# A change to a kernel

A Trainium2 kernel in raw Bass. Each change is traced through the code before it is run; then its result is given, and at the end why.

## The inputs

From the reference program:

~~~python
D_MODEL = 1024
BATCH = 1
SEQ = 256
DEPTH = 2
GRID_W = 64
CTX_LEN = 256
N_BRANCH = 4
BRANCH_WIDTH = 256
POOL_WIDTH = 256
POOL_GROUPS = 4
POOL_GROUP_DIM = POOL_WIDTH // POOL_GROUPS
POOL_WINDOWS = (2, 4, 8, 16)
NA_HEADS = 4
NA_HEAD_DIM = 64
NA_WIDTH = NA_HEADS * NA_HEAD_DIM
NA_ROWS = 8
NA_COLS = 16
DIFF_HEADS = 4
DIFF_HEAD_DIM = 32
DIFF_QK_WIDTH = DIFF_HEADS * 2 * DIFF_HEAD_DIM
DIFF_V_WIDTH = DIFF_HEADS * 2 * DIFF_HEAD_DIM
MLA_HEADS = 4
MLA_NOPE_DIM = 64
MLA_ROPE_DIM = 32
MLA_V_DIM = 64
MLA_Q_RANK = 256
MLA_KV_RANK = 128
FFN_HIDDEN = 2816
N_ADA = 9
ROPE_BASE = 10000.0
Q_BLOCK = 128
NORM_EPS = 1e-6
NEG_INF = -1e30
MIX_SPLITS = (POOL_WIDTH, NA_WIDTH, NA_WIDTH, NA_WIDTH, DIFF_QK_WIDTH, DIFF_QK_WIDTH, DIFF_V_WIDTH, MLA_Q_RANK, MLA_KV_RANK, MLA_ROPE_DIM, N_BRANCH * D_MODEL)
MIX_IN_WIDTH = sum(MIX_SPLITS)
kernel_name = 'hybrid_pool_na_diff_mla_dit_block'
~~~

The reference program's inputs, by name, type and shape:

~~~text
x: float32 [1, 256, 1024]
c: float32 [1, 1024]
ctx: float32 [1, 256, 1024]
c_ctx: float32 [1024]
ada_w: float32 [2, 1024, 9216]
ada_b: float32 [2, 9216]
norm_g: float32 [2, 3, 1024]
ffn_w_in: float32 [2, 2, 1024, 5632]
ffn_w_out: float32 [2, 2, 2816, 1024]
mix_w_in: float32 [2, 1024, 6304]
pool_w: float32 [2, 4, 64, 64]
pool_scale: float32 [2, 256]
na_rpb: float32 [2, 4, 15, 31]
diff_lambda: float32 [2, 4, 32]
diff_subln_g: float32 [2, 64]
mla_q_norm_g: float32 [2, 256]
mla_kv_norm_g: float32 [2, 128]
mla_w_qb: float32 [2, 256, 384]
mla_w_kvb: float32 [2, 128, 512]
branch_w_out: float32 [2, 4, 256, 1024]
mix_w_out: float32 [2, 1024, 1024]
final_norm_g: float32 [1024]
~~~

## The kernel

This version passes the check below. Parts that the changes do not touch are left out, as marked.

~~~python
from contextlib import ExitStack
import numpy as np
import concourse.bass as bass
from concourse import mybir
F32 = mybir.dt.float32
F32R = mybir.dt.float32r
ALU = mybir.AluOpType
ACT = mybir.ActivationFunctionType
AX_X = mybir.AxisListType.X
P = 128
D = 1024
KT = D // P
LAT = 256
CTX = 256
TOK = LAT + CTX
DEPTH = 2
# ... lines 17 to 22 left out
GRID_ROWS = LAT // GRID_W
RPB_USED = 2 * GRID_ROWS - 1
POOL_WINDOWS = (2, 4, 8, 16)
ROT = 32
ROPE_STEPS = 3 * (5 + 4)
POOL_TILES = (2, 5, 7)
LAM_INIT = [0.8 - 0.6 * float(np.exp(-0.3 * l)) for l in range(DEPTH)]
# ... lines 30 to 46 left out
ROTATED = [("dq", 0), ("dq", 1), ("dk", 0), ("dk", 1), ("kr", 0)]
# ... lines 48 to 52 left out
ADA_GROUP = 256
ADA_GROUPS = 3 * D // ADA_GROUP
ADA_SLOTS = 2 * ADA_GROUPS
ADA_ROWS = 4
def mixing_stages():
    def gates(br, half):
        return [("gate", br, 4 * half + n) for n in range(4)]
# ... lines 60 to 100 left out
def host_constants():
    t = np.arange(LAT)
    pos = np.stack([t // GRID_W, t % GRID_W]).astype(np.float32)
    half, quarter = ROT // 2, ROT // 4
    inv = (np.float32(10000.0) ** (-np.arange(0, half, 2, dtype=np.float32) / np.float32(half))).astype(np.float32)
    cos = np.zeros((P, LAT), np.float32)
    sin = np.zeros((P, LAT), np.float32)
    perm = np.zeros((P, P), np.float32)
    for f in range(P):
        a, r = (f % ROT) // half, f % half
# ... lines 111 to 117 left out
    blocks = np.kron(np.eye(2), np.ones((64, 64))).astype(np.float32)
    ones = np.ones((P, P), np.float32)
# ... lines 120 to 124 left out
    return np.concatenate([cos, sin, perm, ident, blocks, ones, mask, pair], axis=1)
def pool_matrices():
    out = np.zeros((LAT, 4, LAT), np.float32)
    for g, w in enumerate(POOL_WINDOWS):
        for i in range(LAT):
            lo, hi = max(i - w // 2, 0), min(i - w // 2 + w, LAT)
            out[lo:hi, g, i] += np.float32(1.0) / np.float32(hi - lo)
            out[i, g, i] -= 1.0
    return np.ascontiguousarray(out.reshape(2, P, 4, LAT).transpose(1, 2, 0, 3))
# ... lines 134 to 138 left out
def build(nc, stack, t):
# ... lines 140 to 156 left out
    tab = sb("tab", [P, 2 * LAT + 4 * P + GRID_W + 2])
    cos, sin = tab[:, 0:LAT], tab[:, LAT:2 * LAT]
    perm, ident, blocks, ones = [tab[:, 2 * LAT + n * P:2 * LAT + (n + 1) * P] for n in range(4)]
    mask = tab[:, 2 * LAT + 4 * P:2 * LAT + 4 * P + GRID_W]
    pair = tab[0:ADA_ROWS, 2 * LAT + 4 * P + GRID_W:]
# ... lines 162 to 178 left out
    y_h = view("y_h", 26, 2, F32R)
    y_l = view("y_l", 28, 2, F32R)
    m_h = view("m_h", 0, 8, F32R)
    m_l = view("m_l", 8, 8, F32R)
    def unit(n):
        return arena[:, n, :]
    def token_major(what):
        u = tok_unit[what]
        return arena[:, u:u + 2, :].rearrange("p a (t c) -> p (a t) c", c=256)
    x_tok = arena[:, 0:8, :].rearrange("p (t a) n -> p t (a n)", t=4)
    out_tok = arena[:, 0:4, :].rearrange("p (t a) n -> p t (a n)", t=2)
    rows = arena[:, 8, :].rearrange("p (a n) -> p a n", a=4)
    lam_row = arena[0:1, 9, :]
    norm_tmp = [unit(40 + n) for n in range(4)]
    pool_mat = arena[:, 32:36, :].rearrange("p g (t n) -> p g t n", t=2)
    pooled = arena[:, 36:38, :]
    y = arena[:, U_Y:U_Y + 2, :]
    tanh_buf = [unit(38 + n) for n in range(4)]
    mtmp = [unit(42), unit(43)]
    ada_rows = [unit(40)[0:ADA_ROWS, 0:ADA_GROUP]] + [rstd[0:ADA_ROWS, 0:ADA_GROUP]] * (3 * DEPTH - 1)
    w_qb = silu.rearrange("p a n -> p (a n)")[:, 0:768].rearrange("p (k n) -> p k n", k=2)
    w_kvb = prod[:, 0, :]
    w_pool = prod[:, 1, 0:256].rearrange("p (g n) -> p g n", g=2)
# ... lines 202 to 208 stand in the diff
        return cols[:, l * P + sub * 24:l * P + sub * 24 + 24]
    def norm_g_cols(l, sub):
        return cols[:, 72 + (l * 3 + sub) * KT:72 + (l * 3 + sub + 1) * KT]
    final_g = cols[:, 120:128]
    cond_cols = cols[:, P + 72:P + 88]
    def pool_scale_col(l, p):
        return cols[:, P + 88 + 2 * l + p:P + 89 + 2 * l + p]
    def q_g_col(l, p):
        return cols[:, P + 92 + 2 * l + p:P + 93 + 2 * l + p]
    def kv_g_col(l):
        return cols[:, P + 96 + l:P + 97 + l]
    def subln_col(l):
        return cols[:, P + 98 + l:P + 99 + l]
    eps_col = small[:, 0:1]
    subln_g = [small[:, 1 + l:2 + l] for l in range(DEPTH)]
    neg_lam = [small[:, 3 + l:4 + l] for l in range(DEPTH)]
    def neg_max(comp):
        return small[:, 8 + comp % 8:9 + comp % 8]
    def exp_bias(comp):
        return small[:, 16 + comp % 8:17 + comp % 8]
    def exp_sum(comp):
        return small[:, 24 + comp % 8:25 + comp % 8]
# ... lines 231 to 234 left out
    def rstd_count(q, half):
        return sum(len(halves(tokens(j // 3, j % 3))) for j in range(q)) + half + 1
# ... lines 237 to 241 left out
    def norm_tmp_final(k):
        return unit(8 + k // 2)[:, k % 2 * LAT:(k % 2 + 1) * LAT]
# ... lines 244 to 250 left out
    lam_step, lam_exp, lam_bc, lam_ready = sem("lam_step"), sem("lam_exp"), sem("lam_bc"), sem("lam_ready")
    ada_rows_copied = sem("ada_rows_copied")
    ada_cols_ready, mod_step, mods_ready, gates_ready = [sem(n) for n in ("ada_cols_ready", "mod_step", "mods_ready", "gates_ready")]
# ... lines 254 to 261 left out
    pooled_t, pooled_ready, pool_y_t, y_pool_ready = sem("pooled_t"), sem("pooled_ready"), sem("pool_y_t"), sem("y_pool_ready")
    msq_ready, msum_ready, mstd_ready, mrstd_ready, mnorm_ready = [sem(n) for n in ("msq_ready", "msum_ready", "mstd_ready", "mrstd_ready", "mnorm_ready")]
    rot_ready, rope_step = sem("rot_ready"), sem("rope_step")
    mla_t, mla_ready, kr_spread, mrot_ready = [sem(n) for n in ("mla_t", "mla_ready", "kr_spread", "mrot_ready")]
    score_ready, biased, max_step, max_ready = [sem(n) for n in ("score_ready", "biased", "max_step", "max_ready")]
    exp_ready, inv_step, probs_ready = [sem(n) for n in ("exp_ready", "inv_step", "probs_ready")]
# ... lines 268 to 274 left out
    def tokens(l, sub):
        return LAT if (l, sub) == (DEPTH - 1, 2) else TOK
    def query_tokens(l):
        return TOK if l < DEPTH - 1 else LAT
    def halves(n):
        return [(0, slice(0, LAT)), (1, slice(LAT, TOK))][:n // LAT]
    units = [attention_units(l) for l in range(DEPTH)]
    unit0 = [0, len(units[0])]
    comp_at, n_comps = {}, 0
    for l in range(DEPTH):
        for n, u in enumerate(units[l]):
            k = 2 if u[0] == DIFF_BR else 1
            comp_at[l, n] = list(range(n_comps, n_comps + k))
            n_comps += k
    unit_of_comp = {cc: unit0[l] + n for (l, n), v in comp_at.items() for cc in v}
# ... lines 290 to 298 left out
    def stage_events(l, k):
# ... lines 300 to 307 left out
            return 5 if l < DEPTH - 1 or item[0] == "proj" else 3
        def follows(m):
            return m > 0 and events[-1][0] == "item" and (items[m][0] == "branch" or (
                items[m][0] == "ada" and m + 1 < len(items) and items[m + 1][0] == "branch" and items[m - 1][0] == "gate"))
        total, spent = sum(cost(it) for it in items), 0
        done = 0
        events = []
        for n in range(len(us) + 1):
            if n < len(us):
                events.append(("unit", us[n]))
            while done < len(items) and (n == len(us) or follows(done) or (spent + cost(items[done]) / 2) * (len(us) + 1) <= (n + 1) * total):
                events.append(("item", slot + done, items[done]))
                spent += cost(items[done])
                done += 1
        if us:
            events.append(("close",))
        first_item = next(m for m, e in enumerate(events) if e[0] == "item")
        if k == 0:
            events[first_item + 1:first_item + 1] = [("pool_y",)]
        elif k == 1:
            events.insert(events.index(("unit", us[2])), ("split",))
            events.insert(events.index(("unit", us[1])), ("subnorm_end",))
            events.insert(first_item, ("subnorm",))
        elif k > 1:
            events[0:0] = [("split",)]
        return events
    def bank_uses(l):
        uses, tanhs, gates, projs = {}, 32 * l, 32 * l, PROJ_ALL * l + PROJ_SLOTS
        order = 0
        for k in range(len(stages)):
            for e in stage_events(l, k):
                if e[0] == "pool_y":
                    for p in range(2):
                        uses["pool_y", p] = (order, y_pool_ready, l + 1)
                        order += 1
                elif e[0] == "subnorm":
                    for p in range(2):
                        uses["subnorm", p] = (order, dstd_ready, 2 * l + p + 1)
                        order += 1
                elif e[0] == "item" and e[2][0] == "gate":
                    tanhs += 1
                    uses[e[2]] = (order, tanh_ready, tanhs)
                    order += 1
                elif e[0] == "item" and e[2][0] == "proj":
                    projs += 1
                    uses[e[2]] = (order, proj_ready, projs)
                    order += 1
                elif e[0] == "item" and e[2][0] == "branch":
                    for n in range(4):
                        gates += 1
                        uses["branch", e[2][1], 4 * e[2][2] + n] = (order, gated, gates)
                        order += 1
# ... lines 360 to 388 left out
    def _(sp):
# ... lines 390 to 412 left out
        for l in range(DEPTH):
            for sub in range(3):
# ... lines 415 to 417 left out
                if sub != 1:
# ... lines 419 to 426 left out
                    per = out_slots(l, sub)
                    def load_out(i, b=b, w_out=w_out, ada=ada, per=per, ada_col=ada_col):
                        for c in range(4):
                            for part, (k0, kn) in enumerate(OUT_PARTS):
                                s = per * c + part * (per // 3)
                                if per == 6:
# ... lines 433 to 436 left out
                                load(b, i, 4 * per, s, lambda col: w_out[:, k0:k0 + kn, bass.ds(col, P)],
# ... lines 438 to 471 left out
    def _(pool):
        pool.dma_start(lam_row[:, 0:256], t["diff_lambda"].rearrange("l q d -> (l q d)").rearrange("(a n) -> a n", a=1)).then_inc(lam_loaded, 16)
# ... lines 474 to 491 left out
        for l in range(DEPTH):
# ... lines 493 to 511 left out
            for hd in range(4):
                for b in range(2):
                    pool.tensor_tensor(bias[:, hd, b], bias[:, hd, b],
                                       mask.unsqueeze(1).to_broadcast([P, GRID_ROWS, GRID_W]), ALU.add).then_inc(bias_ready, 1)
            n = query_tokens(l)
            for br in range(1, 4):
                for c in range(KT):
# ... lines 519 to 522 left out
                    pool.tensor_tensor(acc, acc, mtmp[c % 2][:, 0:n], ALU.add).then_inc(macc_ready, 1)
            norm(3 * l + 2, tokens(l, 2))
    @block.tensor
    def _(pe):
# ... lines 527 to 541 left out
        def slot_products(b, i, body_slots, s, dst, mh, ml, kt=KT, first=True, last=True):
            at = (b + s) % RING
            pe.wait_ge(w_lo_ready, i * body_slots + (b + s + 1))
            for k in range(kt):
                mm = three_passes(dst, w_hi[:, at, k, :], w_lo[:, at, k, :], mh(k), ml(k),
                                  first and k == 0, last and k == kt - 1)
            mm.then_inc(w_used, 1)
        def ada_slot(b, i, body_slots, s, bank, part):
            at = (b + s) % RING
            pe.wait_ge(w_lo_ready, i * body_slots + (b + s + 1))
            hi, lo = wide(w_hi, at, 4), wide(w_lo, at, 4)
            for k in range(4):
                pe.matmul(ps[0:ADA_ROWS, bank, 0:ADA_GROUP], s4[:, 4 * part + k, :], lo[:, k, :], start=(part == 0 and k == 0), stop=False)
                mm = pe.matmul(ps[0:ADA_ROWS, bank, 0:ADA_GROUP], s4[:, 4 * part + k, :], hi[:, k, :], start=False, stop=(part == 1 and k == 3))
            mm.then_inc(w_used, 1)
        def ada_columns(q, i, group, bank, per=6):
            pe.wait_ge(ada_rows_copied, i * per + (q * ADA_GROUPS + group + 1))
            for n in range(2):
                mm = pe.matmul(ps[:, bank, bass.ds(i * (4 * per) + (ADA_GROUP + 4 * group + 2 * n), 2)],
                               ada_rows[q][:, n * P:(n + 1) * P], pair, start=True, stop=True)
            return mm
        def norm_sum(q, n):
            pe.wait_ge(ssq_ready, KT * (q + 1))
            pe.matmul(ps[:, SUM_BANK, 0:n], ones, ssq[:, 0:n], start=True, stop=True).then_inc(sums_ready, 1)
        def first_slots(q, b, banks, n):
            for k in range(KT):
                pe.wait_ge(xl_ready, q * KT + k + 1)
                for s in range(2):
# ... lines 570 to 572 left out
                    mm = three_passes(ps[:, banks[s], 0:n], w_hi[:, at, k, :], w_lo[:, at, k, :],
                                      xh[:, k, 0:n], xl[:, k, 0:n], k == 0, k == KT - 1)
                    if k == KT - 1:
                        mm.then_inc(w_used, 1)
        def ffn_phase(l, sub, f):
# ... lines 578 to 594 left out
            per = out_slots(l, sub)
            def out_body(i):
                for c in range(4):
                    if not (isinstance(i, int) and i == 0):
                        pe.wait_ge(h_ready, i * 4 + ((u - 1) * KT + c - 3))
                    for part, (k0, kn) in enumerate(OUT_PARTS):
                        s = per * c + part * (per // 3)
                        if per == 6:
# ... lines 603 to 605 left out
                            if j % 2 == 0 and j > 0:
                                ada_columns(3 * l + sub + 1, i, j // 2 - 1, 0)
                            ada_slot(b, i, 24, s, 0, j % 2)
# ... lines 609 to 611 left out
                        slot_products(b, i, 4 * per, s, ps[:, 4 + c, 0:n],
                                      lambda k: hid_h[:, k0 + k, 0:n], lambda k: hid_l[:, k0 + k, 0:n],
                                      kn, part == 0, part == 2)
                if per == 6 and c == 3:
                    mm = ada_columns(3 * l + sub + 1, i, 5, 0)
                    if i == 1:
                        mm.then_inc(ada_cols_ready, 1)
            for i in range(2):
                out_body(i)
        def project(l, slot, what, banks):
# ... lines 622 to 628 left out
            per = n // P // 2
            for tt in range(n // P):
                dst, tokens_of = ps[:, banks[tt // per], tt % per * 256:(tt % per + 1) * 256], slice(tt * P, (tt + 1) * P)
                for k in range(KT):
                    mm = three_passes(dst, xh[:, k, tokens_of], xl[:, k, tokens_of],
                                      w_hi[:, at:at + 2, k, :], w_lo[:, at:at + 2, k, :], k == 0, k == KT - 1)
            mm.then_inc(w_used, 2)
# ... lines 636 to 653 left out
        def latent_sums(l, n):
            pe.wait_ge(msq_ready, 3 * l + 3)
            pe.matmul(ps[:, 0, 0:n], ones, unit(U_P)[:, 0:n], start=True, stop=False)
            pe.matmul(ps[:, 0, 0:n], ones, unit(U_P + 1)[:, 0:n], start=False, stop=True)
            pe.matmul(ps[:, 1, :], ones, unit(U_P + 2), start=True, stop=True).then_inc(msum_ready, 1)
        def latent_queries(l, n):
            pe.wait_ge(mnorm_ready, l + 1)
            pe.wait_ge(mix_loaded, 32 * (l + 1))
            for hd in range(4):
                for k in range(2):
                    mm = pe.matmul(ps[0:96, 2 + hd, 0:n], w_qb[:, k, hd * 96:(hd + 1) * 96],
                                   unit(feat["qa", k])[:, 0:n], start=(k == 0), stop=(k == 1))
                mm.then_inc(mla_t, 1)
        def latent_keys_values(l):
            for hd in range(4):
                if hd >= 2:
                    pe.wait_ge(mla_ready, 10 * l + hd - 1)
                pe.matmul(ps[0:64, hd, :], w_kvb[:, hd * P:hd * P + 64], unit(feat["kva", 0]),
                          start=True, stop=True).then_inc(mla_t, 1)
            w_v = w_kvb.rearrange("p (h c) -> p h c", h=4)[:, :, 64:P]
            for tt in range(4):
                if tt % 2 == 0:
                    pe.wait_ge(mla_ready, 10 * l + 3 + tt // 2)
                mm = pe.matmul(ps[:, 4 + tt // 2, tt % 2 * 256:tt % 2 * 256 + 256],
                               unit(feat["kva", 0])[:, tt * P:(tt + 1) * P], w_v, start=True, stop=True)
                if tt % 2:
                    mm.then_inc(mla_t, 1)
        def rotations(l):
            pe.wait_ge(mla_ready, 10 * (l + 1))
            for n, key in enumerate(ROTATED):
                mm = pe.matmul(ps[:, n // 2, n % 2 * LAT:(n % 2 + 1) * LAT], perm, unit(feat[key])[:, 0:LAT], start=True, stop=True)
                if n % 2 or n == 4:
                    mm.then_inc(rot_ready, 1)
            for hd in range(4):
                mm = pe.matmul(ps[64:96, 3 + hd // 2, hd % 2 * LAT:(hd % 2 + 1) * LAT], perm[64:96, 64:96],
                               unit(MQ + hd)[64:96, 0:LAT], start=True, stop=True)
                if hd % 2:
# ... lines 691 to 709 stand in the diff
                q0 = (LAT if is_ctx else 0) + b * P
                k0 = LAT if is_ctx else 0
                for j, cc in enumerate(comp_at[l, n]):
                    if cc >= S_BANKS:
                        pe.wait_ge(exp_ready, cc - S_BANKS + 1)
                    if br == DIFF_BR:
                        r, rn, qt, kt = hd % 2 * 64 + j * 32, 32, feat["dq", hd // 2], feat["dk", hd // 2]
                    elif br == NA_BR:
                        r, rn, qt, kt = hd % 2 * 64, 64, feat["nq", hd // 2], feat["nk", hd // 2]
                    else:
                        r, rn, qt, kt = 0, 96, MQ + hd, MK + hd
                    pe.matmul(ps[:, cc % S_BANKS, 0:TOK - k0], unit(qt)[r:r + rn, q0:q0 + P],
                              unit(kt)[r:r + rn, k0:TOK], start=True, stop=True).then_inc(score_ready, 1)
            def transposes(n):
                u = unit0[l] + n
                _, _, _, is_ctx = us[n]
                pe.wait_ge(probs_ready, u + 1)
                if u >= 1:
                    pe.wait_ge(probs_t_copied, u)
                src = unit(U_P + comp_at[l, n][0] % 4)
                for kt in range(2 if is_ctx else 4):
                    mm = pe.transpose(ps[:, PT_BANK, kt * P:(kt + 1) * P], src[:, kt * P:(kt + 1) * P], ident)
                mm.then_inc(probs_t, 1)
            def values(n):
# ... lines 734 to 741 left out
                for kt in range(kts):
                    mm = pe.matmul(ps[r:r + 64, O_BANK, 0:256],
                                   vals[:, (2 if is_ctx else 0) + kt, hd * 64:(hd + 1) * 64], pt[:, kt, :],
                                   start=(kt == 0), stop=(kt == kts - 1))
                mm.then_inc(attn_t, 1)
            nt = query_tokens(l)
            def item(slot, it):
                if it[0] == "ada":
                    if it[1] % 2 == 0 and it[1] > 0:
                        ada_columns(3 * l + 2, 0, it[1] // 2 - 1, ada_bank(1))
                    ada_slot(slot, 0, 0, 0, ada_bank(1), it[1] % 2)
                elif it[0] == "branch":
                    at, br = slot % RING, it[1]
                    pe.wait_ge(w_lo_ready, slot + 1)
                    pe.wait_ge(y_l_ready, 4 * l + branch_order.index(br) + 1)
                    for c in range(4):
                        key = ("branch", br, 4 * it[2] + c)
                        bank_free(pe, l, key)
                        for k in range(2):
                            mm = three_passes(ps[:, stream_bank(l, key), 0:nt], w_hi[:, at, 4 * k + c, :], w_lo[:, at, 4 * k + c, :],
                                              y_h[:, k, 0:nt], y_l[:, k, 0:nt], k == 0, k == 1)
                        mm.then_inc(branch_t if c < 3 else w_used, 1)
                else:
                    bank_free(pe, l, it)
                    if it[0] == "proj":
                        what, c, _ = PROJ_NA[it[1]]
                        if what not in TOKEN_MAJOR:
                            project(l, slot, what, (stream_bank(l, it),))
                        elif c == 1:
                            project(l, slot, what, (stream_bank(l, ("proj", it[1] - 1)), stream_bank(l, it)))
                    else:
                        slot_products(slot, 0, 0, 0, ps[:, stream_bank(l, it), 0:nt], lambda k: xh[:, k, 0:nt], lambda k: xl[:, k, 0:nt])
            nt = query_tokens(l)
            for k in range(len(stages)):
# ... lines 776 to 783 stand in the diff
                        if n + 2 < len(us):
                            scores(n + 2)
                        transposes(n)
                        if n % 2 == 0 and n > mine[0]:
                            values(n - 1)
                    elif e[0] == "item":
                        item(e[1], e[2])
                    elif e[0] == "close":
                        values(mine[-1])
                    elif e[0] == "pool_y":
                        for p in range(2):
                            bank_free(pe, l, ("pool_y", p))
                            mm = pe.matmul(ps[:, stream_bank(l, ("pool_y", p)), 0:nt], w_pool[:, p, :], pooled[:, p, 0:nt], start=True, stop=True)
                        mm.then_inc(pool_y_t, 1)
                    elif e[0] == "subnorm":
                        for p in range(2):
                            bank_free(pe, l, ("subnorm", p))
                            pe.wait_ge(dsq_ready, 2 * l + p + 1)
                            pe.matmul(ps[:, stream_bank(l, ("subnorm", p)), 0:nt], blocks, sq[:, p, 0:nt],
                                      start=True, stop=True).then_inc(dsum_ready, 1)
            ada_columns(3 * l + 2, 0, ADA_GROUPS - 1, ada_bank(1)).then_inc(ada_cols_ready, 1)
            b = base[l, 1, "mixout"]
            u = update_index(l, 1)
            for i in range(2):
                for s in range(4):
                    at = (b + s) % RING
                    if i > 0:
                        pe.wait_ge(h_ready, (u - 1) * KT + i * 4 + s - 3)
                    else:
                        pe.wait_ge(gated, 32 * (l + 1))
                    pe.wait_ge(w_lo_ready, b + 4 * i + s + 1)
                    for k in range(KT):
                        if i == 0 and s == 0:
                            pe.wait_ge(m_l_ready, l * KT + k + 1)
                        mm = three_passes(ps[:, 4 + s, 0:nt], w_hi[:, at, k, :], w_lo[:, at, k, :],
                                          m_h[:, k, 0:nt], m_l[:, k, 0:nt], k == 0, k == KT - 1)
                    mm.then_inc(w_used, 1)
        for k in range(4):
            transpose_input(k)
# ... lines 823 to 831 stand in the diff
        first_ada(1)
# ... lines 833 to 841 stand in the diff
                    norm_sum(3 * l + sub, tokens(l, sub))
                if sub != 1:
                    ffn_phase(l, sub, 2 * l + sub // 2)
                else:
                    proj_phase(l)
                    mixing_phase(l)
        norm_sum(3 * DEPTH, LAT)
        for tt in range(2):
            for k in range(KT):
                pe.wait_ge(fin_ready, k + 1)
                mm = pe.transpose(ps[:, 2 * tt + k // 4, k % 4 * P:(k % 4 + 1) * P], norm_tmp_final(k)[:, tt * P:(tt + 1) * P], ident)
                if k % 4 == 3:
                    mm.then_inc(fin_t, 1)
    @block.scalar
    def _(act):
        def split(b, i, body_slots, s):
            at = (b + s + AHEAD) % RING
            act.wait_ge(w_loaded[at], i * (body_slots // RING * 16) + 16 * ((b + s + AHEAD) // RING + 1))
            if not (isinstance(i, int) and i * body_slots + b + s + AHEAD < RING):
                act.wait_ge(w_used, i * body_slots + (b + s + AHEAD - RING + 1))
            if rotary_slot(b, i, s):
                act.copy(four(w_hi, at), four_of(raw, at)).then_inc(w_hi_ready, 1)
                return
            act.copy(w_hi[:, at], raw[:, at]).then_inc(w_hi_ready, 1)
# ... lines 866 to 886 left out
        for half in range(2):
            act.dma_start(rows[98:100, 1, half * 64:half * 64 + 64], t["diff_subln_g"]).then_inc(rows_loaded, 16)
# ... lines 889 to 891 left out
        act.copy(s4[:, :, 0:2].rearrange("p k w -> p w k"), sc[:, :, :]).then_inc(s4_ready, 1)
        def input_tile(k):
            act.wait_ge(xt_ready, k + 1)
            act.copy(h[:, k, :], ps[:, k % 4, :]).then_inc(xt_copied, 1)
# ... lines 896 to 899 left out
        def copy_ada_rows(q, used, bank):
            act.wait_ge(w_used, used)
            act.copy(ada_rows[q], ps[0:ADA_ROWS, bank, 0:ADA_GROUP]).then_inc(ada_rows_copied, 1)
# ... lines 903 to 913 left out
        def ffn_phase(l, sub, f):
            n = tokens(l, sub)
            b = base[l, sub, "in"]
            def body(i):
                for p in range(2):
# ... lines 919 to 925 left out
                    act.copy(hid_h[:, bass.ds(i * 2 + p, 1), 0:n].rearrange("p a n -> p (a n)"), prod[:, p, 0:n]).then_inc(hid_h_ready, 1)
# ... lines 927 to 931 left out
            per = out_slots(l, sub)
            def out_body(i):
                for c in range(4):
                    for part in range(per):
                        maybe_split(b, i, 4 * per, per * c + part)
                        if per == 6 and part % 2 == 1 and (3 * c + part // 2) % 2 == 1:
                            copy_ada_rows(u, i * 24 + (b + per * c + part), 0)
                    squares(u, i, 4, c, n)
            steps(act, 2, 12, out_body, peel=(l, sub) == (DEPTH - 1, 2))
        def mix_phase(l):
            n = query_tokens(l)
            b = base[l, 1, "proj"]
            def projected(slot, what, c, banks):
                m = n if what in QUERY_ONLY else TOK
                if what in TOKEN_MAJOR:
# ... lines 947 to 949 left out
                    per = m // P // 2
                    for j, bank in enumerate(banks):
                        act.copy(token_major(what)[:, j * per:(j + 1) * per, :],
                                 ps[:, bank, 0:per * 256].rearrange("p (t n) -> p t n", n=256)).then_inc(proj_ready, 1)
# ... lines 954 to 960 left out
                    act.mul(unit(feat[what, c])[:, 0:m], ps[:, bank, 0:m], 0.125).then_inc(proj_ready, 1)
                else:
                    act.copy(unit(feat[what, c])[:, 0:m], ps[:, bank, 0:m]).then_inc(proj_ready, 1)
            def mla_copies(first, last):
                for j in range(first, last):
                    act.wait_ge(mla_t, 10 * l + j + 1)
                    if j < 4:
                        act.copy(unit(MQ + j)[0:96, 0:n], ps[0:96, 2 + j, 0:n]).then_inc(mla_ready, 1)
                    elif j < 8:
                        act.copy(unit(MK + j - 4)[0:64, :], ps[0:64, j - 4, :]).then_inc(mla_ready, 1)
                    else:
                        act.copy(token_major("mv")[:, 2 * (j - 8):2 * (j - 8) + 2, :],
                                 ps[:, j - 4, :].rearrange("p (t n) -> p t n", t=2)).then_inc(mla_ready, 1)
            for s, (what, c, _) in enumerate(PROJ):
                split(b, 0, 0, s)
                projected(b + s, what, c, (6, 7) if what in TOKEN_MAJOR else (6 + s % 2,))
                if s == 3:
                    act.wait_ge(msum_ready, l + 1)
                    root(unit(U_P)[:, 0:n], ps[:, 0, 0:n], 256)
                    root(unit(U_P + 2), ps[:, 1, :], 128).then_inc(mstd_ready, 1)
                elif s == 6:
                    mla_copies(0, 4)
                elif s == 7:
# ... lines 984 to 990 stand in the diff
                width = CTX if is_ctx else TOK
                scale = {DIFF_BR: 32 ** -0.5, MLA_BR: 96 ** -0.5, NA_BR: 1.0}[br]
                for cc in comp_at[l, m]:
                    act.wait_ge(max_ready, cc + 1)
                    if cc >= 4:
                        act.wait_ge(probs_t, unit_of_comp[cc - 4] + 1)
                    act.activation(unit(U_P + cc % 4)[:, 0:width], ps[:, cc % S_BANKS, 0:width], ACT.Exp,
                                   bias=exp_bias(cc), scale=scale, accum_out=exp_sum(cc)).then_inc(exp_ready, 1)
            def copy_t(m):
                u = unit0[l] + m
                _, _, qb, is_ctx = us[m]
                v = u // 2
                act.wait_ge(probs_t, u + 1)
                if v >= 2:
                    act.wait_ge(attn_t, v - 1)
                kts = 2 if is_ctx else 4
                pt = arena[:, U_PT + v % 2 * 2:U_PT + v % 2 * 2 + 2, :].rearrange("p a (t q) -> p (a t) q", q=256)
                act.copy(pt[:, 0:kts, qb * P:(qb + 1) * P],
                         ps[:, PT_BANK, 0:kts * P].rearrange("p (t q) -> p t q", q=P)).then_inc(probs_t_copied, 1)
            def copy_out(m):
                br, hd, _, is_ctx = us[m]
                v = (unit0[l] + m) // 2
                act.wait_ge(attn_t, v + 1)
                r, q0 = hd % 2 * 64, LAT if is_ctx else 0
                act.wait_ge(y_l_ready, 4 * l + branch_order.index(br))
                act.copy(y[r:r + 64, hd // 2, q0:q0 + LAT], ps[r:r + 64, O_BANK, 0:LAT]).then_inc(attn_ready, 1)
            def item(slot, it):
                split(slot, 0, 0, 0)
                if it[0] == "ada" and it[1] % 2 == 1:
                    copy_ada_rows(3 * l + 2, slot + 1, ada_bank(1))
# ... lines 1021 to 1030 left out
            for k in range(len(stages)):
# ... lines 1032 to 1035 left out
                for e in stage_events(l, k):
# ... lines 1037 to 1051 left out
                    elif e[0] == "pool_y":
# ... lines 1053 to 1057 left out
                        act.copy(y_h[:, :, 0:n], y[:, :, 0:n]).then_inc(y_h_ready, 1)
# ... lines 1059 to 1062 left out
                    elif e[0] == "split":
                        if k == 1:
                            act.wait_ge(dnorm_ready, 2 * (l + 1))
                        else:
                            act.wait_ge(attn_ready, (unit0[l] + stage_units[l][k - 1][-1] + 1) // 2)
                        act.wait_ge(w_used, base[l, 1, "mix"] + sum(len(items) for _, items in stages[:k]))
                        act.copy(y_h[:, :, 0:n], y[:, :, 0:n]).then_inc(y_h_ready, 1)
            for c in range(KT):
                act.wait_ge(macc_ready, 24 * l + 16 + c + 1)
                act.copy(m_h[:, c, 0:n], unit(U_MACC + c)[:, 0:n]).then_inc(m_h_ready, 1)
            b = base[l, 1, "mixout"]
            u = update_index(l, 1)
            def out_body(i):
                for c in range(4):
                    split(b, i, 4, c)
                    squares(u, i, 4, c, n)
            steps(act, 2, 4, out_body)
        for k in range(AHEAD):
            input_tile(k)
            split(-AHEAD, 0, 0, k)
        def first_ada(i):
            for s in range(4):
                split(0, i, 4, s)
# ... lines 1086 to 1092 stand in the diff
        deviations(0, TOK)
        act.wait_ge(lam_step, 2)
        act.activation(lam_row[:, 392:396], lam_row[:, 384:388], ACT.Exp).then_inc(lam_exp, 1)
        with act.Fori(2, ADA_SLOTS // 4) as i:
            first_ada(i)
        act.wait_ge(mods_ready, 1)
        for l in range(DEPTH):
            for sub in range(3):
                if (l, sub) != (0, 0):
                    deviations(3 * l + sub, tokens(l, sub))
                shift_tiles(3 * l + sub, tokens(l, sub))
                if sub != 1:
                    ffn_phase(l, sub, 2 * l + sub // 2)
                else:
                    mix_phase(l)
        deviations(3 * DEPTH, LAT)
        for tt in range(2):
            for a in range(2):
                act.wait_ge(fin_t, 2 * tt + a + 1)
                act.copy(out_tok[:, tt, a * 512:(a + 1) * 512], ps[:, 2 * tt + a, :]).then_inc(fin_copied, 1)
    @block.vector
    def _(dve):
        def split(b, i, body_slots, s):
# ... lines 1116 to 1124 left out
        def add_squares(u, i, step, c, n):
            dve.wait_ge(sq_ready, i * step + (u * KT + c + 1))
            dve.wait_ge(ssq_ready, i * step + (u * KT + c))
            dve.tensor_tensor(ssq[:, 0:n], ssq[:, 0:n], sq[:, c % 2, 0:n], ALU.add).then_inc(ssq_ready, 1)
# ... lines 1129 to 1132 left out
        for l in range(DEPTH):
            dve.tensor_scalar(subln_g[l], subln_col(l), 1.0 - LAM_INIT[l], None, ALU.mult).then_inc(cols_ready, 1)
# ... lines 1135 to 1138 left out
        dl = lam_row[:, 0:256].rearrange("o (a b d) -> o a b d", a=4, b=2)
        dve.tensor_tensor(lam_row[:, 256:384].rearrange("o (a d) -> o a d", a=4), dl[:, :, 0, :], dl[:, :, 1, :], ALU.mult).then_inc(lam_step, 1)
        dve.wait_ge(lam_step, 1)
        dve.reduce_sum(lam_row[:, 384:388], lam_row[:, 256:384].rearrange("o (a d) -> o a d", a=4), AX_X).then_inc(lam_step, 1)
        def add_input_squares(k):
# ... lines 1144 to 1146 left out
            else:
                dve.wait_ge(ssq_ready, k)
                dve.tensor_tensor(ssq[:, :], ssq[:, :], sq[:, k % 2, :], ALU.add).then_inc(ssq_ready, 1)
        def modulation(l, sub, bank):
            q = 3 * l + sub
            m = mods[:, q % 2]
            acc = ps[:, bank, ADA_GROUP:ADA_GROUP + 6 * KT].rearrange("p (n c) -> p n c", c=2)
            dve.wait_ge(ada_cols_ready, q + 1)
            dve.tensor_tensor(m, acc, ada_b_cols(l, sub).unsqueeze(2).to_broadcast([P, 3 * KT, 2]), ALU.add).then_inc(mod_step, 1)
            dve.wait_ge(mod_step, q + 1)
            dve.scalar_tensor_tensor(out=m[:, 8:16, :], in0=m[:, 8:16, :], scalar=1.0,
                                     in1=norm_g_cols(l, sub).unsqueeze(2).to_broadcast([P, KT, 2]), op0=ALU.add, op1=ALU.mult).then_inc(mods_ready, 1)
            dve.tensor_scalar(m[:, 16:24, :], m[:, 16:24, :], 0.5, None, ALU.mult).then_inc(gates_ready, 1)
# ... lines 1160 to 1163 left out
        def norm(l, sub):
# ... lines 1165 to 1178 left out
            for k in range(KT):
# ... lines 1180 to 1182 left out
                for w, cols_of in halves(n):
                    last = dve.scalar_tensor_tensor(out=xl[:, k, cols_of], in0=norm_tmp[k % 4][:, cols_of], scalar=m[:, k, w:w + 1],
                                                    in1=xh[:, k, cols_of], op0=ALU.add, op1=ALU.subtract)
                last.then_inc(xl_ready, 1)
        def update(l, sub, i, c, bank, n, used):
# ... lines 1188 to 1192 left out
            for w, cols_of in halves(n):
                gate = m[:, bass.ds(tile + 16, 1), w:w + 1].rearrange("p a n -> p (a n)")
                last = dve.scalar_tensor_tensor(out=hk[:, cols_of], in0=ps[:, bank, cols_of], scalar=gate,
                                                in1=hk[:, cols_of], op0=ALU.mult, op1=ALU.add)
# ... lines 1197 to 1201 left out
        def ffn_phase(l, sub, f):
# ... lines 1203 to 1222 left out
            per = out_slots(l, sub)
            def out_body(i):
                for c in range(4):
                    for part in range(per):
                        maybe_split(b, i, 4 * per, per * c + part)
                    update(l, sub, i, c, 4 + c, n, i * (4 * per) + (b + per * (c + 1)))
                    add_squares(update_index(l, sub), i, 4, c, n)
            steps(dve, 2, 12, out_body, peel=(l, sub) == (DEPTH - 1, 2))
            if per == 6:
                nl, nsub = (l, 1) if sub == 0 else (l + 1, 0)
                modulation(nl, nsub, 0)
        rope = [0]
        def rotate(dst, partner, rows_of):
            a, c = sq[rows_of, 0, 0:LAT], sq[rows_of, 1, 0:LAT]
            dve.tensor_tensor(a, partner, sin[rows_of, :], ALU.mult).then_inc(rope_step, 1)
            dve.tensor_tensor(c, dst, cos[rows_of, :], ALU.mult).then_inc(rope_step, 1)
            rope[0] += 2
            dve.wait_ge(rope_step, rope[0])
            rope[0] += 1
            return dve.tensor_tensor(dst, a, c, ALU.add).then_inc(rope_step, 1)
        def mix_phase(l):
            n = query_tokens(l)
            b = base[l, 1, "proj"]
            for s in range(PROJ_SLOTS):
# ... lines 1247 to 1258 left out
                elif s == 10:
                    for j, key in enumerate(ROTATED):
                        dve.wait_ge(rot_ready, 3 * l + j // 2 + 1)
                        if j:
                            dve.wait_ge(rope_step, rope[0])
                        rotate(unit(feat[key])[:, 0:LAT], ps[:, j // 2, j % 2 * LAT:(j % 2 + 1) * LAT], slice(0, P))
                    dve.wait_ge(rope_step, rope[0])
                    for hd in range(4):
                        last = dve.tensor_copy(unit(MK + hd)[64:96, :], unit(feat["kr", 0])[64:96, :])
                    last.then_inc(kr_spread, 1)
                    rows_of = slice(64, 96)
                    for hd in range(4):
                        dve.wait_ge(mrot_ready, 2 * l + hd // 2 + 1)
                        dve.wait_ge(rope_step, rope[0])
                        rotate(unit(MQ + hd)[rows_of, 0:LAT], ps[rows_of, 3 + hd // 2, hd % 2 * LAT:(hd % 2 + 1) * LAT], rows_of)
            us = units[l]
            def maxima(m):
                br, hd, qb, is_ctx = us[m]
                width = CTX if is_ctx else TOK
                for cc in comp_at[l, m]:
                    bank = ps[:, cc % S_BANKS, 0:width]
                    dve.wait_ge(score_ready, cc + 1)
                    if br == NA_BR and not is_ctx:
                        dve.wait_ge(bias_ready, 8 * (l + 1))
                        dve.tensor_tensor(bank[:, 0:LAT], bank[:, 0:LAT],
                                          bias[:, hd, qb].rearrange("p i k -> p (i k)"), ALU.add).then_inc(biased, 1)
# ... lines 1285 to 1291 left out
            def normalise(m):
                br, _, _, is_ctx = us[m]
                width = CTX if is_ctx else TOK
                cs = comp_at[l, m]
# ... lines 1296 to 1300 left out
                if br == DIFF_BR:
                    second = unit(U_P + cs[1] % 4)[:, 0:width]
                    dve.tensor_tensor(exp_inv2(cs[0]), exp_inv(cs[1]), neg_lam[l], ALU.mult).then_inc(inv_step, 1)
                    dve.tensor_scalar(first, first, exp_inv(cs[0]), None, ALU.mult).then_inc(inv_step, 1)
                    dve.wait_ge(inv_step, inv_count(l, m))
                    dve.scalar_tensor_tensor(out=first, in0=second, scalar=exp_inv2(cs[0]), in1=first,
                                             op0=ALU.mult, op1=ALU.add).then_inc(probs_ready, 1)
                else:
                    dve.tensor_scalar(first, first, exp_inv(cs[0]), None, ALU.mult).then_inc(probs_ready, 1)
            if l == 0:
                dve.wait_ge(lam_ready, 2)
            def item(slot, it):
# ... lines 1313 to 1315 left out
                for c in range(4 * it[2], 4 * it[2] + 4):
# ... lines 1317 to 1329 left out
                    dve.scalar_tensor_tensor(out=dst, in0=tanh_buf[c % 4][:, 0:n], scalar=1.0,
                                             in1=ps[:, stream_bank(l, ("branch", it[1], c)), 0:n],
                                             op0=ALU.add, op1=ALU.mult).then_inc(gated, 1)
# ... lines 1333 to 1361 left out
            modulation(l, 2, ada_bank(1))
# ... lines 1363 to 1368 left out
                    add_squares(update_index(l, 1), i, 4, c, n)
            steps(dve, 2, 4, out_body)
        def inv_count(l, m):
            total = 0
            for ll in range(l + 1):
                for mm, u in enumerate(units[ll]):
                    if (ll, mm) > (l, m):
                        break
                    total += 4 if u[0] == DIFF_BR else 1
            return total
        for k in range(AHEAD):
            add_input_squares(k)
            split(-AHEAD, 0, 0, k)
        def first_ada(i):
            for s in range(4):
                split(0, i, 4, s)
                if isinstance(i, int) and 4 * i + s + AHEAD < KT:
                    add_input_squares(4 * i + s + AHEAD)
        first_ada(0)
        first_ada(1)
        dve.wait_ge(lam_exp, 1)
        e = lam_row[:, 392:396].rearrange("o (l a) -> o l a", l=2)
        dve.tensor_tensor(lam_row[:, 400:402], e[:, :, 1], e[:, :, 0], ALU.subtract).then_inc(lam_step, 1)
# ... lines 1392 to 1401 stand in the diff
                    inverse_deviations(3 * l + sub, tokens(l, sub))
                norm(l, sub)
                if sub != 1:
                    ffn_phase(l, sub, 2 * l + sub // 2)
                else:
                    mix_phase(l)
        q = 3 * DEPTH
        inverse_deviations(q, LAT)
        dve.wait_ge(rstd_ready, rstd_count(q, 0))
        for k in range(KT):
            dve.scalar_tensor_tensor(out=norm_tmp_final(k), in0=h[:, k, 0:LAT], scalar=final_g[:, k:k + 1],
                                     in1=rstd[:, 0:LAT], op0=ALU.mult, op1=ALU.mult).then_inc(fin_ready, 1)
def arena_offset(nc, arena):
    return nc.lookup_mloc(arena).addr
_INPUTS = ["x", "c", "ctx", "c_ctx", "ada_w", "ada_b", "norm_g", "ffn_w_in", "ffn_w_out", "mix_w_in",
           "pool_w", "pool_scale", "na_rpb", "diff_lambda", "diff_subln_g", "mla_q_norm_g",
           "mla_kv_norm_g", "mla_w_qb", "mla_w_kvb", "branch_w_out", "mix_w_out", "final_norm_g"]
def kernel(**inputs):
    import concourse.bacc as bacc
    from concourse.bass_utils import run_bass_kernel_spmd
    nc = bacc.Bacc("TRN2", target_bir_lowering=False, num_devices=1)
    arrays = {name: np.ascontiguousarray(inputs[name]) for name in _INPUTS}
    arrays["tables"] = host_constants()
# ... lines 1425 to 1427 left out
    aps["out"] = nc.dram_tensor("out", (1, LAT, D), F32, kind="ExternalOutput").ap()
# ... lines 1429 to 1431 left out
~~~

## The check

Each version is built for the chip and then run in the instruction-level simulator with its race detector on. The run must end, and the outputs must be finite and agree with the reference within bounds. A version can fail by a data race, a semaphore race, a deadlock, NaN or inf, wrong values, a read of memory that it has not written, or a refusal by the build. The simulator fills memory that was never written with NaN and refuses most reads of bytes that still belong to an earlier tile.

## Change 1, to the kernel above

~~~diff
--- before.py
+++ after.py
@@ -202,7 +202,7 @@
     rpb_rows = nc.dram_tensor("rpb_rows", [DEPTH, 4, RPB_USED, GRID_W, RPB_COLS], F32).ap()
     ps = stack.enter_context(nc.psum_tensor("ps", [P, 8, TOK], F32))
     SUM_BANK, PT_BANK, O_BANK, S_BANKS = 6, 4, 5, 3
-    ADA0_BANK = 4
+    ADA0_BANKS, ADA0_COLS = (4, 7), 5
     def ada_bank(sub):
         return 3 if sub == 1 else 0
     def ada_b_cols(l, sub):
@@ -691,19 +691,18 @@
                     mm.then_inc(mrot_ready, 1)
         def pooled_sums(l, n):
             pe.wait_ge(pool_loaded, 16 * 5 * (l + 1))
-            pe.wait_ge(rope_step, (l + 1) * ROPE_STEPS)
+            pe.wait_ge(rope_step, l * ROPE_STEPS + 3 * len(ROTATED))
             u = token_major("pool")
             for g in range(4):
                 r = g % 2 * 64
                 for half in range(n // LAT):
                     for tt in range(2):
-                        mm = pe.matmul(ps[r:r + 64, (5, 3)[g // 2], half * LAT:(half + 1) * LAT],
+                        mm = pe.matmul(ps[r:r + 64, (5, 2)[g // 2], half * LAT:(half + 1) * LAT],
                                        u[:, 2 * half + tt, g * 64:(g + 1) * 64], pool_mat[:, g, tt, :],
                                        start=(tt == 0), stop=(tt == 1))
             mm.then_inc(pooled_t, 1)
         def mixing_phase(l):
             us = units[l]
-            pe.wait_ge(kr_spread, l + 1)
             pe.wait_ge(proj_ready, l * PROJ_ALL + PROJ_SLOTS)
             def scores(n):
                 br, hd, b, is_ctx = us[n]
@@ -776,8 +775,10 @@
                 mine = stage_units[l][k]
                 if k == 0:
                     scores(0)
+                    pe.wait_ge(pooled_ready, l + 1)
                     scores(1)
-                    pe.wait_ge(pooled_ready, l + 1)
+                    pe.wait_ge(kr_spread, l + 1)
+                    pe.wait_ge(rope_step, (l + 1) * ROPE_STEPS)
                 for e in stage_events(l, k):
                     if e[0] == "unit":
                         n = e[1]
@@ -823,9 +824,9 @@
         pe.wait_ge(s4_ready, 2)
         def first_ada(i):
             for s in range(4):
+                ada_slot(0, i, 4, s, ADA0_BANKS[s // 2], s % 2)
                 if s % 2 == 0 and not (isinstance(i, int) and i + s == 0):
-                    ada_columns(0, i, s // 2 - 1, ADA0_BANK, per=2)
-                ada_slot(0, i, 4, s, ADA0_BANK, s % 2)
+                    ada_columns(0, i, s // 2 - 1, ADA0_COLS, per=2)
                 if isinstance(i, int) and i == 0:
                     transpose_input(4 + s)
         first_ada(0)
@@ -833,9 +834,9 @@
         norm_sum(0, TOK)
         with pe.Fori(2, ADA_SLOTS // 4) as i:
             first_ada(i)
-        ada_columns(0, 0, ADA_GROUPS - 1, ADA0_BANK).then_inc(ada_cols_ready, 1)
+        ada_columns(0, 0, ADA_GROUPS - 1, ADA0_COLS).then_inc(ada_cols_ready, 1)
         pe.wait_ge(lam_step, 3)
-        pe.matmul(ps[:, 5, 0:2], ones[0:1, :], lam_row[:, 400:402], start=True, stop=True).then_inc(lam_bc, 1)
+        pe.matmul(ps[:, ADA0_BANKS[0], 0:2], ones[0:1, :], lam_row[:, 400:402], start=True, stop=True).then_inc(lam_bc, 1)
         for l in range(DEPTH):
             for sub in range(3):
                 if (l, sub) != (0, 0):
@@ -984,7 +985,7 @@
                     mla_copies(4, 10)
             act.wait_ge(pooled_t, l + 1)
             act.copy(pooled[:, 0, 0:n], ps[:, 5, 0:n])
-            act.copy(pooled[:, 1, 0:n], ps[:, 3, 0:n]).then_inc(pooled_ready, 1)
+            act.copy(pooled[:, 1, 0:n], ps[:, 2, 0:n]).then_inc(pooled_ready, 1)
             us = units[l]
             def exps(m):
                 br, _, _, is_ctx = us[m]
@@ -1086,7 +1087,7 @@
                 if isinstance(i, int) and 4 * i + s + AHEAD < KT:
                     input_tile(4 * i + s + AHEAD)
                 if s % 2 == 1:
-                    copy_ada_rows(0, i * 4 + (s + 1), ADA0_BANK)
+                    copy_ada_rows(0, i * 4 + (s + 1), ADA0_BANKS[s // 2])
         first_ada(0)
         first_ada(1)
         act.wait_ge(eps_set, 1)
@@ -1392,10 +1393,10 @@
         inverse_deviations(0, TOK)
         with dve.Fori(2, ADA_SLOTS // 4) as i:
             first_ada(i)
-        modulation(0, 0, ADA0_BANK)
+        modulation(0, 0, ADA0_COLS)
         dve.wait_ge(lam_bc, 1)
         for l in range(DEPTH):
-            dve.tensor_scalar(neg_lam[l], ps[:, 5, l:l + 1], -LAM_INIT[l], None, ALU.add).then_inc(lam_ready, 1)
+            dve.tensor_scalar(neg_lam[l], ps[:, ADA0_BANKS[0], l:l + 1], -LAM_INIT[l], None, ALU.add).then_inc(lam_ready, 1)
         for l in range(DEPTH):
             for sub in range(3):
                 if (l, sub) != (0, 0):
~~~

### Trace

1. The hunks in order.
   - Constants: `ADA0_BANK = 4` becomes row banks (4, 7) and column bank 5.
   - `pooled_sums`: the wait falls from all `rope_step` counts to `l * ROPE_STEPS + 15`; output banks go from (5, 3) to (5, 2).
   - `mixing_phase`: the `kr_spread` wait leaves the top.
   - Stage 0: `pooled_ready` now sits between `scores(0)` and `scores(1)`; `kr_spread` and full `rope_step` follow `scores(1)`.
   - PE `first_ada`: `ada_slot` precedes `ada_columns`; rows alternate between banks 4 and 7, columns go to bank 5.
   - Tail: last columns in bank 5, the lambda broadcast in bank 4.
   - ACT: the second pooled copy reads bank 2; row copies read `ADA0_BANKS[s // 2]`.
   - DVE: `modulation(0, 0, ...)` reads bank 5, `neg_lam` reads bank 4.

2. Row banks. Is a row bank overwritten before ACT has copied it? Group g uses bank 4 for even g and 7 for odd g, both on PE (`s // 2`) and on ACT (s=1 gives 4, s=3 gives 7). PE issues slot(g, part 0), then columns(g-1), then slot(g, part 1). Before slot(g, 0), columns(g-2) has waited `ada_rows_copied` >= g-1, so group g-2, the last user of that bank, is copied. For i=2, s=0 (group 4) the preceding columns call was group 2, which waited for 3. For the last group, 11, slot(11, 0) follows columns(9), which waited for 10. This closes.

3. The single `ada_rows[0]` buffer. Can ACT's copy of group g overwrite it while columns(g-1) still reads? The copy waits `w_used` = 2g+2, incremented by slot(g, 1), which PE issues after columns(g-1). The Trainium skill's TensorE page says matmuls start and complete in program order, so columns(g-1) is complete. Closed.

4. Accumulation bits. Columns now fall between part 0 and part 1 of a row group, each with `start=True`. By the Trainium skill's PSUM page a start clears a bank's bits in the written quadrants; here it clears bank 5, while the open row group is in bank 4 or 7. Column pairs are each single matmuls, so cleared bits lose no data. Columns run from 256 to 303, exactly the 48 that `modulation` reads. Closed.

5. Lambda. Bank 4 was last written by group 10, copied before columns(10). `ada_columns(..., ADA_GROUPS - 1, ...)` waits for 12 copies, so the broadcast into bank 4 meets no ACT reader. `modulation` reads bank 5 concurrently, a different bank. The next phase's PE writes follow `xl_ready` from `norm`, later than both reads in DVE order. `transpose_input` appears from `ps[:, k % 4, :]` to use banks 0 to 3, `norm_sum` bank 6. The earliest prologue's use of bank 7 is left out. Nothing printed goes wrong here.

6. Could the swapped order hang PE? Slot(g+1, 0) needs only its split weights. ACT's copy of group g waits for slot(g, 1), already issued. Then columns(g) waits for that copy, whose producer does not need columns(g). No cycle.

7. `pooled_sums` threshold. Each `rotate` increments `rope_step` three times; five `ROTATED` entries give 15, and before the head rotations DVE waits `rope_step >= rope[0]`, so 15 in layer 0 and 27+15=42 in layer 1 mean exactly the first five are complete. These read banks 0, 1 and 2 (`j // 2`). Head rotations read banks 3 and 4. Writing 5 and 2 then is disjoint from them; bank 5's MLA copy is covered by `mla_ready` 10*(l+1). Closed. Its call site is left out, but must follow `rotations`.

8. Delayed waits. Do `scores(0)` and `scores(1)` need `kr_spread`? `subnorm` is inserted at stage 1 and its split waits `dnorm_ready`, so stage 0 holds the differential units, reading `dq` and `dk`, all rotated by count 15. `kr_spread` concerns `MK` only. PT bank 4 is written after the full rope wait. Closed.

9. Does `scores(0)` touch bank 2 before `pooled_ready`? Score banks are `cc % S_BANKS`, S_BANKS = 3. In layer 0 unit 0 has cc 0 and 1: banks 0 and 1. Unit 1 has cc 2 and 3: banks 2 and 0, after `pe.wait_ge(pooled_ready, l + 1)`. Layer 0 is safe.

10. Layer 1 continues the count, since `n_comps` is not reset. The body of `attention_units` is left out, but layer 0 has `query_tokens` = 512, each unit covers 128 queries (`q0:q0 + P`), and all 512 columns of `y` are split for each branch. So each head takes 4 units: 16 units per branch, with 1, 2 and 1 components for NA, DIFF and MLA: 16+32+16 = 64. Layer 1 unit 0, a DIFF unit, gets cc 64 and 65. 64 % 3 = 1, 65 % 3 = 2. So `scores(0)` writes bank 2, columns 0 to 511.

11. Does any wait order that write after ACT's read `act.copy(pooled[:, 1, 0:n], ps[:, 2, 0:n])`? PE's nearest waits before it are:
    - `proj_ready` at PROJ_ALL + PROJ_SLOTS: ACT raises it in its projection loop, before the pooled copies.
    - `exp_ready` >= 62 and 63: layer 0 work, finished long before.
    - `rope_step` 42: DVE work, not ACT.

    `pooled_ready` 2 comes only after `scores(0)`. ACT waits `pooled_t`, copies bank 5, then bank 2. PE can meanwhile run cc 64 and cc 65. Nothing orders the score write and the pooled read: same bank, same bytes (columns 0 to 255). The PSUM page warns that TensorE writing beside a ScalarE read of one bank and quadrant is a collision and is not arbitrated. In the passing version the pooled sums sat in banks 5 and 3, outside the score banks, so the late wait was harmless.

12. Remaining places. The wait order after `scores(1)` adds no cycle: cc 3 waits `exp_ready` 1, whose ACT and DVE producers need only rotations PE already issued. Operands are legal: ACT and DVE reading PSUM, PE writing it.

13. Weighing. The ada rework and the shorter rope wait close. The one fault is in layer 1, where component 65 lands in bank 2 while ACT may still read the pooled sums from it. The missing order holds on every schedule, so a detector should report it before any wrong pooled value could be compared. A data race is the forecast; wrong values would be the second guess.

Verdict before the run: it fails with a data race (chance of passing: 6 in 100).

### Result

The version failed with a data race.

~~~text
PsumBankConflict: PSUM bank conflict (core 0): PE WRITE(ps) and the earlier Activation READ(ps) both use PSUM bank 2, partitions 0-31, and nothing orders them: the earlier instruction is Activation instruction #994 and engine PE is only synchronized with Activation instructions through #992.
Prior Instruction I-13277 : ACT TensorCopy out=[dt.float32@arena_set+18944:[[22528, 128], [1, 256]]] in=[dt.float32@ps_set+1024:[[4096, 128], [1, 256]]]  update:S[pooled_ready]++1
Current Instruction I-8201 :  PE Matmult wait:S[exp_ready]>=63 out=[dt.float32@ps_set+1024:[[4096, 128], [1, 512]]] in=[dt.float32@arena_set+721920:[[22528, 32], [1, 512]], dt.float32@arena_set+720896:[[22528, 32], [1, 128]]] start_tensor_calc=True stop_tensor_calc=True tile_size=(32, 128) tile_position=(32, 0)  update:S[score_ready]++1
~~~

## Trying a fix

Step 11 found this. The message's `exp_ready` >= 63 marks component 65; its PE write starts at `ps` element 1024, bank 2. The unordered Activation read, #994, is the second pooled copy. PE must wait for `pooled_ready` before `scores(0)`, which covers either layer's bank rotation.

~~~diff
--- before.py
+++ after.py
@@ -775,6 +775,6 @@
                 mine = stage_units[l][k]
                 if k == 0:
+                    pe.wait_ge(pooled_ready, l + 1)
                     scores(0)
-                    pe.wait_ge(pooled_ready, l + 1)
                     scores(1)
                     pe.wait_ge(kr_spread, l + 1)
~~~

Every score write now follows both pooled copies. No cycle arises: ACT's copies need only `pooled_t`, likely raised before `mixing_phase`, and earlier projection work. The `kr_spread` and full `rope_step` waits stay after both scores, so the shortened rotation wait remains. The message came from layer 1, after the prologue and layer 0 had run, which makes a hidden fault there unlikely. Left-out arena units remain a small risk. Chance of passing: 92 in 100.

The patched version passed the check.

The pass confirms that ordering the first scores behind the pooled copies removes the race in the simulator; it does not test a chip. The patch cures the fault but adds more order than needed. Layer 0's first scores, which touch neither pooled bank, now wait too, and their overlap with the copies is given up. Making the earlier wait only in layer 1 would also do. That `pooled_t` is raised before `mixing_phase` rested on a left-out call site.

## Why change 1 failed

Accesses by two different engines to one PSUM bank and quadrant, here a read and a write, need an order between them. The rule comes from the message and the Trainium skill's PSUM page. Before the change, banks 5 and 3 lay outside the three score banks, so the late wait did no harm. That page has the hardware raise an error and colliding readers mostly get wrong data, so on a chip the failing version could end with that error and wrong pooled values (not run).

The trace in hindsight. Steps 9 to 11 decided it, and they hold. Step 10 inferred the component count with `attention_units` left out, and step 8 inferred that differential units come first. The message agrees with both: its wait gives component 65, and its 32-partition operand at tile position (32, 0) is the second component of a differential unit.

Step 12 is false in "need only rotations PE already issued". Exp of component 0 also stands behind ACT's `pooled_t` wait and needs `score_ready` 1. PE has issued both of those before `scores(1)`, so the conclusion of no cycle stands.

Step 5's bank 7 in the left-out prologue and step 7's call site remain unseen; the patched version keeps both of those changes and passed.

To carry over. When a buffer moves into a bank of a rotating set whose counter runs across layers, compute the bank index for each layer's first use, and check that the wait on the buffer's last reader precedes it.
